# A change to a kernel

A Trainium2 kernel in raw Bass. Each change is traced through the code before it is run; then its result is given, and at the end why.

## The inputs

From the reference program:

~~~python
D_MODEL = 2048
BATCH = 1
SEQ = 256
DEPTH = 1
CHUNK = 64
D_MIX = D_MODEL
HEAD_DIM = 128
LRU_HEADS = 6
D_LRU = LRU_HEADS * HEAD_DIM
CONV_A = 4
LRU_C = 8.0
CONV_GROUPS = 4
D_CONV = CONV_GROUPS * HEAD_DIM
CONV_B = 3
SB_HEADS = 6
D_SB = SB_HEADS * HEAD_DIM
Q_BLOCK = 128
IN_SPLIT_SIZES = (D_LRU, D_LRU, D_CONV, D_CONV, D_CONV, D_SB, D_SB, D_SB)
D_IN = 2 * D_LRU + 3 * D_CONV + 3 * D_SB
N_GROUPS = 4
EXPERTS_PER_GROUP = 8
N_EXPERTS = N_GROUPS * EXPERTS_PER_GROUP
TOP_K = 2
D_EXPERT = 512
ROW_BLOCK = 128
EPS = 1e-6
kernel_name = 'hymba_style_rglru_shortconv_stickbreak_hiermoe'
_drawn_inputs = setup_inputs
def setup_inputs(seed: int = 0) -> dict:
    key = jax.random.key(seed)
    ks = jax.random.split(key, 24)
    f32 = jnp.float32
    nrm = lambda k, shape, sc: jax.random.normal(k, shape, f32) * sc
    u = jax.random.uniform(ks[9], (DEPTH, D_LRU), f32, minval=0.9, maxval=0.999)
    sig = u ** (1.0 / LRU_C)
    lam = jnp.log(sig) - jnp.log1p(-sig)
    return {
        'x': jax.random.normal(ks[0], (BATCH, SEQ, D_MODEL), f32),
        'norm_mix': 1.0 + nrm(ks[1], (DEPTH, D_MODEL), 0.1),
        'w_in': nrm(ks[2], (DEPTH, D_MODEL, D_IN), D_MODEL ** -0.5),
        'conv_a_w': nrm(ks[3], (DEPTH, CONV_A, D_LRU), CONV_A ** -0.5),
        'conv_a_b': nrm(ks[4], (DEPTH, D_LRU), 0.02),
        'lru_wa': nrm(ks[5], (DEPTH, LRU_HEADS, HEAD_DIM, HEAD_DIM), HEAD_DIM ** -0.5),
        'lru_ba': nrm(ks[6], (DEPTH, D_LRU), 0.02),
        'lru_wx': nrm(ks[7], (DEPTH, LRU_HEADS, HEAD_DIM, HEAD_DIM), HEAD_DIM ** -0.5),
        'lru_bx': nrm(ks[8], (DEPTH, D_LRU), 0.02),
        'lru_lam': lam,
        'conv_b_w': nrm(ks[10], (DEPTH, CONV_B, D_CONV), CONV_B ** -0.5),
        'q_norm': 1.0 + nrm(ks[11], (DEPTH, HEAD_DIM), 0.1),
        'k_norm': 1.0 + nrm(ks[12], (DEPTH, HEAD_DIM), 0.1),
        'mix_norm': 1.0 + nrm(ks[13], (DEPTH, D_MIX), 0.1),
        'w_out': nrm(ks[14], (DEPTH, D_MIX, D_MODEL), D_MIX ** -0.5),
        'norm_ffn': 1.0 + nrm(ks[15], (DEPTH, D_MODEL), 0.1),
        'w_router_group': nrm(ks[16], (DEPTH, D_MODEL, N_GROUPS), D_MODEL ** -0.5),
        'b_router_group': nrm(ks[17], (DEPTH, N_GROUPS), 0.01),
        'w_router_expert': nrm(ks[18], (DEPTH, D_MODEL, N_EXPERTS), D_MODEL ** -0.5),
        'b_router_expert': nrm(ks[19], (DEPTH, N_EXPERTS), 0.01),
        'w_gate': nrm(ks[20], (DEPTH, N_EXPERTS, D_MODEL, D_EXPERT), D_MODEL ** -0.5),
        'w_up': nrm(ks[21], (DEPTH, N_EXPERTS, D_MODEL, D_EXPERT), D_MODEL ** -0.5),
        'w_down': nrm(ks[22], (DEPTH, N_EXPERTS, D_EXPERT, D_MODEL), D_EXPERT ** -0.5),
    }
def setup_inputs(seed=0):
    import zlib
    import numpy as np
    out = dict(_drawn_inputs(seed))
    spreads = {}
    factors = {'lru_ba': 8.0, 'lru_bx': 8.0, 'b_router_group': 8.0, 'b_router_expert': 4.225}
    for name, (base, spread) in spreads.items():
        noise = np.random.default_rng([zlib.crc32(name.encode()), seed]).standard_normal(out[name].shape)
        drawn = base * np.exp(spread * noise) if base else spread * noise
        out[name] = __import__('jax').numpy.asarray(drawn.astype(out[name].dtype))
    for name, factor in factors.items():
        out[name] = (out[name] * factor).astype(out[name].dtype)
    return out
~~~

## The kernel

This version passes the check below. Parts that the changes do not touch are left out, as marked.

~~~python
from contextlib import ExitStack
import numpy as np
import concourse.bass as bass
from concourse import mybir
F32 = mybir.dt.float32
F32R = mybir.dt.float32r
BF16 = mybir.dt.bfloat16
I32 = mybir.dt.int32
ALU = mybir.AluOpType
ACT = mybir.ActivationFunctionType
AX = mybir.AxisListType.X
P = 128
EPS = 1e-6
MASKED = -1e30
LRU_C = 8.0
def hymba_layer(nc, x, norm_mix, w_in, conv_a_w, conv_a_b, lru_wa, lru_ba, lru_wx, lru_bx, lru_lam,
                conv_b_w, q_norm, k_norm, mix_norm, w_out, norm_ffn, w_router_group, b_router_group,
                w_router_expert, b_router_expert, w_gate, w_up, w_down, out):
    _, SEQ, D = x.shape
    TILES = SEQ // P
    KC = D // P
# ... lines 22 to 25 left out
    NG = w_router_group.shape[2]
    NE = w_router_expert.shape[2]
    EG = NE // NG
    F = w_gate.shape[3]
    FC = F // P
    assert (TILES, KC, FC, HA, HB, HC) == (2, 16, 4, 6, 4, 6)
    PW = 256
    PIECE = KC * PW * 4
# ... lines 34 to 42 left out
    N_IN = len(order)
    N_OUT = D // PW
    N_MIX = N_IN + N_OUT
# ... lines 46 to 54 left out
    H = KC // 2
    DB = D // 4
# ... lines 57 to 60 left out
    w_gate_p = w_gate[0].rearrange("e (p c) f -> e p c f", c=KC)
    w_up_p = w_up[0].rearrange("e (p c) f -> e p c f", c=KC)
    w_down_p = w_down[0].rearrange("e (p c) n -> e p c n", c=FC)
    with ExitStack() as ctx:
        def sem(name):
            return ctx.enter_context(nc.semaphore(name))
        base = 16512
        def at(name, shape, dt, offset):
            return nc.alloc_sbuf_tensor_at(name, [P] + shape, dt, offset=base + offset)
        o_proj = 6 * PIECE + TILES * D * 4 + 2 * KC * SEQ * 4
        w_split = at("w_split", [4, 4, 2, PW], F32R, 4 * PIECE)
        w_hi, w_lo = w_split[:, :, :, 0, :], w_split[:, :, :, 1, :]
        ring_at = [(i - 1) % MIX_RING * PIECE for i in range(MIX_RING)] + [i * PIECE for i in (4, 5)] + [o_proj + 16 * SEQ * 4 + i * PIECE for i in range(2)]
        ring = [at(f"ring{i}", [KC * PW], F32, ring_at[i]) for i in range(MOE_RING)]
        twin = [at(f"twin{j}", [2 * KC * PW], F32, ring_at[i]) for j, i in enumerate((6, 1, 3, 4))]
        o = 6 * PIECE
        x_acc = at("x_acc", [TILES, D], F32, o)
        conv_a = at("conv_a", [HA, SEQ], F32, o)
        lru_u = at("lru_u", [HA, SEQ], F32, o + HA * SEQ * 4)
        o += TILES * D * 4
        hT = at("hT", [KC, 2, SEQ], F32R, o)
        hT_hi, hT_lo = hT[:, :, 0, :], hT[:, :, 1, :]
        y_parts = at("y_parts", [KC, 2, SEQ], F32R, o)
        y_hi, y_lo = y_parts[:, :, 0, :], y_parts[:, :, 1, :]
        x_exp = at("x_exp", [KC, QI * SLOTS], F32, o)
# ... lines 86 to 94 left out
        o += KC * SEQ * 4 - 8192
        starter = at("starter", [KC * PW], F32, o)
        y_item1 = at("y_item1", [DB], F32, o)
        give1 = at("give1", [TILES, P], F32, o + 2048)
        o += KC * SEQ * 4
        h_tok = at("h_tok", [TILES, D], F32, o)
        squares_x = at("squares_x", [TILES, D], F32, o + TILES * D * 4)
        proj = at("proj", [BLK_V, SEQ], F32, o)
        x2_perm = at("x2_perm", [TILES, KC, P], F32, o)
# ... lines 104 to 106 left out
        o += BLK_V * SEQ * 4
        v_tok = at("v_tok", [TILES, HC * P], F32, o)
        o += TILES * HC * P * 4
        temp = at("temp", [12, SEQ], F32, o)
        gain_rows = at("gain_rows", [P], F32, o)
        scores0 = at("scores0", [2, 2, TILES * P + P], F32, o)
        scores1 = at("scores1", [2, 2, TILES * P + P], F32, o + 6 * SEQ * 4)
# ... lines 114 to 131 stand in the diff
        fold = at("fold", [SLOTS], F32, o + 512)
        iota_s = at("iota_s", [SLOTS], F32, o + 640)
        prm_rows = at("prm_rows", [P], F32, o + 768)
        prm = at("prm", [96], F32, o + 1280)
        gain_ffn = at("gain_ffn", [KC], F32, o + 1664)
        b_rt = at("b_rt", [NG + NE], F32, o + 1728)
        desc = at("desc", [12], F32, o + 1888)
# ... lines 139 to 143 left out
        ssq = at("ssq", [TILES, 12], F32, o + 2432)
        sel_b = at("sel_b", [TILES, NE], BF16, o + 2528)
        squares = at("squares", [TILES, PW], F32, o + 2688)
        y_item0 = at("y_item0", [DB], F32, o + 2688)
        gain_mix = at("gain_mix", [KC], F32, o + 2688 + 2048)
        table_scratch = at("table_scratch", [8], F32, o + 2688 + 2112)
        give0 = at("give0", [TILES, P], F32, o + 2688 + 2144)
        assert base + o + 2688 + 2144 + 1024 <= 229344
# ... lines 152 to 157 left out
        R_Q, R_K = R_MIX + KC, R_MIX + KC + 1
        R_FFN = R_K + 1
        R_ALL = R_FFN + KC
# ... lines 161 to 166 left out
                       (R_MIX, mix_norm[0].rearrange("(h p) -> h p", p=P)),
                       (R_Q, q_norm), (R_K, k_norm), (R_FFN, norm_ffn[0].rearrange("(h p) -> h p", p=P))]
        PARS = 16 * len(prm_sources)
        ROUTER_PARS = 16 * 5
        banks = ctx.enter_context(nc.psum_tensor("banks", [P, 8, 512], F32))
        bank = [banks[:, i, :] for i in range(8)]
        AUX = 4
# ... lines 174 to 179 stand in the diff
        piece_in = [sem(f"piece_in{i}") for i in range(MOE_RING)]
        starter_in = sem("starter_in")
        consts_ready = sem("consts_ready")
        hi_ready, lo_ready = sem("hi_ready"), sem("lo_ready")
        quarter_used = sem("quarter_used")
        cross_out, proj_free = sem("cross_out"), sem("proj_free")
        aux_full, aux_free = sem("aux_full"), sem("aux_free")
        act_step, dve_step, pool_step = sem("act_step"), sem("dve_step"), sem("pool_step")
        ssq_ready, var_ready, std_ready = sem("ssq_ready"), sem("var_ready"), sem("std_ready")
# ... lines 189 to 202 left out
        u_ready, lru_out = sem("u_ready"), sem("lru_out")
        gelu_ready = sem("gelu_ready")
        cx_ready, yb_ready = sem("cx_ready"), sem("yb_ready")
        rstd_ready = sem("rstd_ready")
        y_sq, y_norm, y_split = sem("y_sq"), sem("y_norm"), sem("y_split")
        y_sq_last = sem("y_sq_last")
        y_hi_ready = sem("y_hi_ready")
# ... lines 210 to 219 stand in the diff
        silu_ready, hid_ready = sem("silu_ready"), sem("hid_ready")
        y_out_act, y_out_dve = sem("y_out_act"), sem("y_out_dve")
        comb_full, acc_done = sem("comb_full"), sem("acc_done")
        gath_full, gath_out = sem("gath_full"), sem("gath_out")
        chosen_made, pick_ready, pick_gate_ready = sem("chosen_made"), sem("pick_ready"), sem("pick_gate_ready")
        give_full, give_ready = sem("give_full"), sem("give_ready")
        MOE_ORDER = [6, 7] + [(N_MIX + i) % MIX_RING for i in range(MIX_RING)] + [4, 5]
        MIX_USES = [len(range(i, N_MIX, MIX_RING)) for i in range(MIX_RING)] + [0] * 4
# ... lines 228 to 254 left out
        def half_of(q, k, part, h):
# ... lines 256 to 260 left out
            return twin[twin_of(k, part)][:, h * KC * PW:(h + 1) * KC * PW]
# ... lines 262 to 283 left out
        def aux(u):
            return bank[AUX + u % 4]
        def main_part(n):
            return banks[:, 2 * (n % 2):2 * (n % 2) + 2, 0:PW]
        def cross_part(n):
            return banks[:, 2 * (n % 2):2 * (n % 2) + 2, PW:2 * PW]
        def proj_place(n):
# ... lines 291 to 293 left out
            return v_tok[:, :, c0:c0 + PW]
# ... lines 295 to 299 left out
        def _(sp):
            for t in range(TILES):
                sp.dma_start(x_acc[:, t, :], x_t[t]).then_inc(x_in[t], 16)
            sp.dma_start(gain_rows[0:KC, :], norm_mix[0].rearrange("(c p) -> c p", p=P)).then_inc(gain_in, 16)
# ... lines 304 to 307 left out
            def router_parameters():
                sp.dma_start(w_rt[:, :, 0:NG], w_router_group[0].rearrange("(c p) g -> p c g", p=P)).then_inc(router_in, 16)
                sp.dma_start(w_rt[:, :, NG:], w_router_expert[0].rearrange("(c p) g -> p c g", p=P)).then_inc(router_in, 16)
                sp.dma_start(b_rt[:, 0:NG], b_router_group.to_broadcast([P, NG])).then_inc(router_in, 16)
                sp.dma_start(b_rt[:, NG:], b_router_expert.to_broadcast([P, NE])).then_inc(router_in, 16)
                sp.dma_start(gain_ffn[:, :], norm_ffn[0].rearrange("(p c) -> p c", c=KC)).then_inc(router_in, 16)
                sp.wait_ge(hT_full, KC // 2)
                sp.dma_start(lru_w[:, 0], lru_wa[0].rearrange("h i j -> i h j")).then_inc(lru_in, 16)
                sp.dma_start(lru_w[:, 1], lru_wx[0].rearrange("h i j -> i h j")).then_inc(lru_in, 16)
            for n in range(N_MIX):
                if n >= MIX_RING:
                    sp.wait_ge(lo_ready, 4 * (n - MIX_RING) + 4)
                dst = ring[n % MIX_RING][:, :].rearrange("p (c n) -> p c n", c=KC)
                if n < N_IN:
                    src = w_in_p[:, :, order[n] * P:order[n] * P + PW]
                else:
                    src = w_out_p[:, :, (n - N_IN) * PW:(n - N_IN + 1) * PW]
# ... lines 325 to 334 left out
                if n == N_IN + 1:
                    sp.wait_ge(lru_out, 1)
                    for t in range(TILES):
                        sp.dma_start(x_acc[:, t, :], x_t[t]).then_inc(x_again, 16)
            def quad(q, n_extra=None):
                def item_pieces(k, e):
                    for i in range(PARTS):
# ... lines 342 to 344 left out
                        elif m < 6:
                            sp.wait_ge(lo_ready, 4 * (N_MIX - 6 + m) + 4)
                        elif m == 6:
                            sp.wait_ge(quarter_used, 4 * N_MIX - 2)
                        elif m <= STARTER:
                            sp.wait_ge(quarter_used, 4 * N_MIX)
# ... lines 351 to 356 left out
                def item_twins(k, e):
                    for part, whole in enumerate((w_gate_p, w_up_p, w_down_p)):
                        j = twin_of(k, part)
                        width = F if part < 2 else D
# ... lines 361 to 387 left out
            sp.wait_ge(table_ready, 1)
# ... lines 389 to 394 left out
            for b in range(8):
                t, n = b // 4, b % 4
                sp.wait_ge(acc_done, (NE - 1) * 8 + (b + 1))
                sp.dma_start(out_t[t][:, n * DB:(n + 1) * DB], x_acc[:, t, n * DB:(n + 1) * DB]).then_inc(out_done, 16)
            sp.wait_ge(out_done, 16 * 8)
        @block.gpsimd
        def _(pool):
            steps = [0]
            def ordered(ins):
                steps[0] += 1
                ins.then_inc(pool_step, 1)
# ... lines 406 to 413 stand in the diff
            pool.memset(ones_b[:, :], 1.0)
            pool.memset(before[:, :], 1.0)
            pool.iota(iota_s[:, :], [[1, SLOTS]], base=1, channel_multiplier=0,
                      allow_small_or_imprecise_dtypes=True)
            pool.iota(iota_e[:, 0:NE], [[1, NE]], base=0, channel_multiplier=0,
                      allow_small_or_imprecise_dtypes=True)
            pool.iota(iota_e[:, NE:NE + NX + QI], [[1, NX + QI]], base=0, channel_multiplier=0,
                      allow_small_or_imprecise_dtypes=True)
            ordered(pool.iota(desc[:, :], [[-1, 12]], base=12, channel_multiplier=0,
# ... lines 423 to 434 stand in the diff
                    ordered(pool.iota(table_scratch[:, 7:8], [[0, 1]], base=0, channel_multiplier=0,
                                      allow_small_or_imprecise_dtypes=True))
            pool.affine_select(out=before[:, :], in_=before[:, :], compare_op=ALU.is_gt, fill=0.0,
                               base=0, pattern=[[1, P]], channel_multiplier=-1).then_inc(consts_ready, 1)
            for t in range(TILES):
                pool.wait_ge(rstd1_ready, t + 1)
                for k in range(2, 4):
                    d = slice(k * D // 4, (k + 1) * D // 4)
                    pool.tensor_scalar(h_tok[:, t, d], x_acc[:, t, d], ssq[:, t, 2:3], None,
# ... lines 444 to 446 left out
            for j in range(HC):
                pool.wait_ge(proj_free, j + 1)
                b = BLK_Q + 2 * j
                square_blocks(temp[:, 2 * j:2 * j + 2, :], proj[:, b:b + 2, :], qk_sq)
            for b in range(HC // 2):
                z = scores[b][:, 0]
                pool.wait_ge(aux_free, U_Z + 2 * b + 2)
                for part in (z[:, :, 0:P], z[:, :, 2 * P:3 * P]):
                    ins = pool.affine_select(out=part, in_=part, compare_op=ALU.is_gt, fill=MASKED,
                                             base=0, pattern=[[0, 2], [-1, P]], channel_multiplier=1)
# ... lines 457 to 472 left out
            pool.wait_ge(proj_free, S_BG)
# ... lines 474 to 477 left out
            for k in range(N_OUT):
                pool.wait_ge(proj_free, N_IN + k + 1)
                rows = slice(k * PW // KC, (k + 1) * PW // KC)
                for t in range(TILES):
                    ins = pool.tensor_copy(x2_perm[:, t, :, rows].rearrange("p c k -> p k c"),
                                           x_acc[:, t, k * PW:(k + 1) * PW].rearrange("p (k c) -> p k c", c=KC))
                ins.then_inc(x2_perm_ready, 1)
        @block.scalar
        def _(act):
            steps = [0]
            def ordered(ins):
                steps[0] += 1
                ins.then_inc(act_step, 1)
                act.wait_ge(act_step, steps[0])
# ... lines 492 to 498 left out
            load_table(ACT.Sqrt)
            for t in range(TILES):
                act.wait_ge(x_in[t], 16)
                act.activation(squares_x[:, t, 0:HEAD_ACT[t]], x_acc[:, t, 0:HEAD_ACT[t]], ACT.Square,
                               accum_out=ssq[:, t, 4:5]).then_inc(ssq_ready, 1)
                act.wait_ge((head_sum, var_ready)[t], 1)
                act.activation(ssq[:, t, 2:3], ssq[:, t, 0:1], ACT.Sqrt, scale=1.0 / D,
                               bias=c_eps[:, 0:1]).then_inc((head_std, std_ready)[t], 1)
            act.wait_ge(rstd1_ready, 1)
            for k in range(2):
                d = slice(k * D // 4, (k + 1) * D // 4)
                act.activation(h_tok[:, 0, d], x_acc[:, 0, d], ACT.Copy, scale=ssq[:, 0, 2:3]).then_inc(h0_ready, 1)
            act.wait_ge(gain_full, 1)
            act.activation(gain_mix[:, :], bank[6][:, 0:KC], ACT.Copy).then_inc(gain_ready, 1)
            def hT_high(quarter):
                if quarter == 0:
                    act.wait_ge(gain_ready, 1)
                for j in (2 * quarter, 2 * quarter + 1):
                    act.wait_ge(hT_full, j + 1)
                    for c in range(2):
                        ins = act.activation(hT_hi[:, 2 * j + c, :], bank[j][:, c * SEQ:(c + 1) * SEQ], ACT.Copy,
# ... lines 520 to 527 left out
            def split_high(n, quarters=range(4)):
                if 0 in quarters and n > 0:
                    act.wait_ge(piece_in[n % MIX_RING], 16 * (n // MIX_RING + 1))
                for k in quarters:
# ... lines 532 to 537 left out
                    src = ring[n % MIX_RING][:, kk * 4 * PW:(kk + 1) * 4 * PW].rearrange("p (c n) -> p c n", c=4)
# ... lines 539 to 590 left out
                act.wait_ge(quarter_used, 4 * (N_IN - 1) + k + 1)
                for need, a, b in Y_RUNS[Y_ORDER[k]]:
                    act.wait_ge(y_norm, need)
                    moved = 4 * (k - Y_ORDER[k])
                    ins = act.activation(y_hi[:, a + moved:b + moved, :], proj[:, y_block(a):y_block(a) + b - a, :], ACT.Copy)
                ins.then_inc(y_hi_ready, 1)
            def after_residual(k):
# ... lines 598 to 604 stand in the diff
            def transposed_x2(k):
                act.wait_ge(x2T_full, k + 1)
# ... lines 607 to 612 stand in the diff
            rstd_a, rstd_b = proj[:, BLK_XA:BLK_XA + HA, :], proj[:, BLK_CG:BLK_CG + HB, :]
            rstd_c = proj[:, BLK_K:BLK_K + HC, :]
            for n in range(N_MIX):
                if n == N_IN:
                    split_high(n, range(1, 3))
                    y_split_high(1)
                    empty_projection(n - 1)
# ... lines 620 to 663 left out
                if n == 16:
# ... lines 665 to 667 left out
                    act.activation(conv_a[:, :, :], conv_a[:, :, :], ACT.Sqrt).then_inc(root_ready, 1)
                if n == 17:
                    for b in range(HC // 2):
                        attention_out(b)
                    act.wait_ge(proj_free, S_XB)
# ... lines 673 to 685 left out
                if n == N_IN:
                    y_split_high(2)
                    norm_log(range(U_YB + 1, U_END), rstd_b[:, 2:])
                    norm_exp(range(U_YB + 1, U_END), rstd_b[:, 2:])
                    y_split_high(3)
                    load_table(ACT.Sqrt)
                if n > N_IN:
                    after_residual(n - N_IN - 1)
                if n > N_IN + 1:
                    transposed_x2(n - N_IN - 2)
# ... lines 696 to 703 stand in the diff
            act.wait_ge(sub_ready, 2)
            act.activation(small[:, TILES * NG:2 * TILES * NG], small[:, TILES * NG:2 * TILES * NG], ACT.Exp).then_inc(e_ready, 1)
            load_table(ACT.Silu)
            def item_step(q, k):
                i = q * QI + k
                begins = first_quad(q) and k == 0
                act.wait_ge(piece_used, i * PARTS + half_order(q).index((0, 1)) + 1)
# ... lines 711 to 725 left out
                act.activation(y_item[k % 2][0:P // 2, :], b_down[0:P // 2, :], ACT.Copy).then_inc(y_out_act, 1)
# ... lines 727 to 737 left out
            act.wait_ge(table_ready, 1)
# ... lines 739 to 744 left out
        def _(dve):
            steps = [0]
            def ordered(ins):
                steps[0] += 1
                ins.then_inc(dve_step, 1)
                dve.wait_ge(dve_step, steps[0])
            def token_rstd(round_):
                dve.wait_ge(std_ready, round_)
# ... lines 753 to 761 stand in the diff
                r, w = ssq[:, t, 2:3], ssq[:, t, 3:4]
                ordered(dve.scalar_tensor_tensor(squares_x[:, t, HEAD_ACT[t]:], x_acc[:, t, HEAD_ACT[t]:], 1.0,
                                                 x_acc[:, t, HEAD_ACT[t]:], ALU.mult, ALU.mult, accum_out=part[:, 1:2]))
                dve.wait_ge(ssq_ready, t + 1)
                dve.tensor_tensor(total, part[:, 0:1], part[:, 1:2], ALU.add).then_inc((head_sum, var_ready)[t], 1)
                dve.wait_ge((head_sum, var_ready)[t], 1)
                ordered(dve.tensor_scalar(var, total, 1.0 / D, EPS, ALU.mult, ALU.add))
                dve.wait_ge((head_std, std_ready)[t], 1)
# ... lines 770 to 772 left out
                dve.scalar_tensor_tensor(r, w, 1.5, r, ALU.add, ALU.mult).then_inc(rstd1_ready, 1)
                dve.wait_ge(rstd1_ready, t + 1)
            for k in range(2):
                d = slice(k * D // 4, (k + 1) * D // 4)
                dve.tensor_scalar(h_tok[:, 1, d], x_acc[:, 1, d], ssq[:, 1, 2:3], None, ALU.mult).then_inc(h1_ready, 1)
            def hT_low(quarter):
                if quarter == 0:
                    dve.wait_ge(gain_ready, 1)
                for j in (2 * quarter, 2 * quarter + 1):
                    dve.wait_ge(hT_hi_ready, j + 1)
                    for c in range(2):
                        ins = dve.scalar_tensor_tensor(hT_lo[:, 2 * j + c, :], bank[j][:, c * SEQ:(c + 1) * SEQ],
# ... lines 785 to 787 left out
            def softplus_lam():
                dve.wait_ge(lam_exp, 1)
                e_, s_, s2 = lru_t[:, 1, :], lru_t[:, 0, :], lru_t[:, 2, :]
                ordered(dve.tensor_scalar(s_, e_, 2.0, None, ALU.add))
# ... lines 792 to 795 left out
                for k in range(8, 0, -1):
                    ordered(dve.scalar_tensor_tensor(lru_c[:, :], lru_c[:, :], 1.0 / (2 * k + 1), s2, ALU.add, ALU.mult))
                ordered(dve.scalar_tensor_tensor(lru_c[:, :], lru_c[:, :], 1.0, s_, ALU.add, ALU.mult))
                ordered(dve.tensor_scalar(s2, prm[:, R_LAM:R_LAM + HA], -1.0, 0.0, ALU.mult, ALU.max))
                ordered(dve.scalar_tensor_tensor(lru_c[:, :], lru_c[:, :], 2.0, s2, ALU.mult, ALU.add))
                ordered(dve.tensor_scalar(lru_c[:, :], lru_c[:, :], 2 * LRU_C, None, ALU.mult))
            def split_low(n, quarters=range(4)):
                for k in quarters:
# ... lines 804 to 808 left out
                    src = ring[n % MIX_RING][:, kk * 4 * PW:(kk + 1) * 4 * PW].rearrange("p (c n) -> p c n", c=4)
                    dve.tensor_tensor(w_lo[:, k], src, w_hi[:, k].bitcast(F32), ALU.subtract).then_inc(lo_ready, 1)
            def add_projection(n):
                dve.wait_ge(cross_out, n + 1)
                dve.tensor_tensor(proj_place(n), proj_place(n), main_part(n), ALU.add).then_inc(proj_free, 1)
# ... lines 814 to 822 left out
            def causal_conv(dst, src, taps, tap_col, bias_col, heads, dst0, src0):
                for h in heads:
                    d, s = dst[:, dst0 + h, :], src[:, src0 + h, :]
                    last = tap_col(taps - 1, h)
                    if bias_col is None:
                        ins = dve.tensor_scalar(d, s, prm[:, last:last + 1], None, ALU.mult)
                    else:
                        ins = dve.tensor_scalar(d, s, prm[:, last:last + 1],
                                                prm[:, bias_col + h:bias_col + h + 1], ALU.mult, ALU.add)
                for back in range(1, taps):
                    ordered(ins)
                    for h in heads:
                        d, s = dst[:, dst0 + h, :], src[:, src0 + h, :]
                        w = tap_col(taps - 1 - back, h)
                        ins = dve.scalar_tensor_tensor(d[:, back:], s[:, 0:SEQ - back], prm[:, w:w + 1],
                                                       d[:, back:], ALU.mult, ALU.add)
                return ins
            def conv_a_heads(j):
                dve.wait_ge(proj_free, S_XA + j + 1)
                causal_conv(conv_a, proj, CONV_A, lambda j, h: R_CA + j * HA + h, R_CAB, range(2 * j, 2 * j + 2), 0,
                            BLK_XA).then_inc(conv_ready, 1)
            def stick(b):
                z, t = scores[b][:, 0], scores[b][:, 1]
                dve.wait_ge(ln_ready, b + 1)
                ordered(dve.scalar_tensor_tensor(t, z, 0.0, t, ALU.max, ALU.add))
                for h in range(2):
                    for a, e in ((0, P), (P, 3 * P)):
                        back = t[:, h, a:e][:, ::-1]
                        ins = dve.tensor_tensor_scan(back, back, back, 0.0, ALU.add, ALU.max)
                ordered(ins)
                dve.tensor_tensor(t, z, t, ALU.subtract).then_inc(logw_ready, 1)
            def normalise_y(pairs, done, rstd, first, chunk0):
                for j in range(pairs):
                    dve.wait_ge(rstd_ready, HC + done + j + 1)
                    for b in range(2):
                        blk, c = first + 2 * j + b, chunk0 + 2 * j + b
# ... lines 859 to 869 left out
            def gated_conv(j):
                dve.wait_ge(proj_free, S_BG + 1 + j)
# ... lines 872 to 874 left out
            def residual(k):
# ... lines 876 to 878 left out
                dst = x_acc[:, :, k * PW:(k + 1) * PW]
                ordered(dve.tensor_tensor(dst, dst, main_part(N_IN + k), ALU.add))
                dve.tensor_tensor(dst, dst, cross_part(N_IN + k), ALU.add).then_inc(proj_free, 1)
            y_, w_ = proj[:, BLK_XA:BLK_XA + HA, :], conv_a[:, :, :]
            for n in range(N_MIX):
# ... lines 884 to 916 left out
                if n == 15:
# ... lines 918 to 920 left out
                    dve.scalar_tensor_tensor(w_, w_, 1.0, y_, ALU.add, ALU.mult).then_inc(expm1_ready, 1)
                if n == 17:
                    dve.wait_ge(u_ready, 1)
                    for h in range(HA):
                        ins = dve.tensor_tensor_scan(proj[:, BLK_XA + h, :], lru_a[:, h, :], lru_u[:, h, :], 0.0,
                                                     ALU.mult, ALU.add)
# ... lines 927 to 936 left out
                    normalise_y(HA // 2, HC // 2, BLK_XA, BLK_GA, 0)
                if n == N_IN:
                    normalise_y(1, (HC + HA) // 2, BLK_CG, BLK_BG, HA)
                    split_low(n, range(3, 4))
                    y_split_low(2)
                    normalise_y(1, (HC + HA) // 2 + 1, BLK_CG + 2, BLK_BG + 2, HA + 2)
# ... lines 943 to 956 stand in the diff
                n = int(np.prod(shape))
                v = small[:, small_at[0]:small_at[0] + n]
                small_at[0] += n
                assert small_at[0] <= small.shape[1]
                if len(shape) == 2:
                    return v.rearrange("p (a b) -> p a b", a=shape[0])
# ... lines 963 to 965 left out
            g_exp = small[:, 0:TT * NG].rearrange("p (t g) -> p t g", t=TT)
            e_exp = small[:, TT * NG:2 * TT * NG].rearrange("p (t g) -> p t g", t=TT)
            lg = take(TT, NG + NE)
            g_one, t4 = take(TT, NG), take(TT, NG)
            g_max, g_mark, pg = take(TT, 1), take(TT, 1), take(TT, 1)
            m1, m2, mark = take(TT, NG), take(TT, NG), take(TT, NG)
            weight1, weight2 = take(TT, NG), take(TT, NG)
            one1, one2, t8 = take(TT, NG, EG), take(TT, NG, EG), take(TT, NG, EG)
            rest, sel = take(TT, NG, EG), take(TT, NG, EG)
            cnt, excl, incl = take(NE), take(NE), take(NE)
            ntab = take(2 + NX + QI)
            lg_g, lg_e = lg[:, :, 0:NG], lg[:, :, NG:].rearrange("p t (g j) -> p t g j", g=NG)
            def over_g(a):
                return a.to_broadcast([P, TT, NG])
            def over_e(a):
                return a.unsqueeze(3).to_broadcast([P, TT, NG, EG])
            desc_g = desc[:, 0:NG].unsqueeze(1).to_broadcast([P, TT, NG])
            desc_e = desc[:, 0:EG].unsqueeze(1).unsqueeze(1).to_broadcast([P, TT, NG, EG])
# ... lines 984 to 990 stand in the diff
            ordered(dve.tensor_reduce(m1, lg_e, AX, ALU.max))
            dve.tensor_tensor(g_exp, lg_g, over_g(g_max), ALU.subtract).then_inc(sub_ready, 1)
            dve.tensor_tensor(t4, lg_g, over_g(g_max), ALU.is_equal)
            ordered(dve.tensor_tensor(t8, lg_e, over_e(m1), ALU.is_equal))
            dve.tensor_tensor(t4, t4, desc_g, ALU.mult)
            ordered(dve.tensor_tensor(t8, t8, desc_e, ALU.mult))
            dve.tensor_reduce(g_mark, t4, AX, ALU.max)
            ordered(dve.tensor_reduce(mark, t8, AX, ALU.max))
            dve.tensor_tensor(g_one, t4, over_g(g_mark), ALU.is_equal)
            ordered(dve.tensor_tensor(one1, t8, over_e(mark), ALU.is_equal))
            ordered(dve.scalar_tensor_tensor(rest, one1, MASKED, lg_e, ALU.mult, ALU.add))
            ordered(dve.tensor_reduce(m2, rest, AX, ALU.max))
# ... lines 1003 to 1005 left out
            ordered(dve.tensor_reduce(mark, t8, AX, ALU.max))
            ordered(dve.tensor_tensor(one2, t8, over_e(mark), ALU.is_equal))
            ordered(dve.tensor_tensor(t8, one1, one2, ALU.add))
            dve.tensor_tensor(sel_b[:, :, :].rearrange("p t (g j) -> p t g j", g=NG), t8, over_e(g_one),
                              ALU.mult).then_inc(sel_ready, 1)
            dve.tensor_tensor(sel, t8, over_e(g_one), ALU.mult)
            dve.wait_ge(e_ready, 2)
            dve.tensor_reduce(pg, g_exp, AX, ALU.add)
            ordered(dve.tensor_scalar(weight1, e_exp, 1.0, None, ALU.add))
            dve.reciprocal(pg, pg)
# ... lines 1016 to 1022 stand in the diff
                r = rank_item[:, :, bass.ds(q * QI, QI)]
                for t in range(TILES):
                    ins = dve.tensor_tensor(chosen[:, t], r[:, t].unsqueeze(2).to_broadcast([P, QI, SLOTS]),
                                            iota_s[:, :].unsqueeze(1).to_broadcast([P, QI, SLOTS]), ALU.is_equal)
                ins.then_inc(chosen_made, 1)
                dve.wait_ge(chosen_made, mark)
                for t in range(TILES):
                    ins = dve.tensor_scalar(pick[:, t], chosen[:, t], ssq[:, t, 2:3], None, ALU.mult)
                ins.then_inc(pick_ready, 1)
            def choose_gates(q):
                g = gate_item[:, :, bass.ds(q * QI, QI)]
                for t in range(TILES):
                    ins = dve.tensor_tensor(pick_gate[:, t], chosen[:, t],
# ... lines 1036 to 1041 stand in the diff
            ordered(dve.tensor_tensor(one2, one2, over_e(weight2), ALU.mult))
            ordered(dve.tensor_tensor(one1, one1, one2, ALU.add))
            ordered(dve.tensor_tensor(gate_item[:, :, 0:NE].rearrange("p t (g j) -> p t g j", g=NG), over_e(g_one),
                                      one1, ALU.mult))
            choose_gates(0)
            M = NX + QI
            it = iota_e[:, NE:NE + M]
            by_item = it.unsqueeze(2).to_broadcast([P, M, NE])
            def by_expert(a):
# ... lines 1051 to 1056 stand in the diff
                ordered(dve.tensor_copy(excl, incl))
                ordered(dve.tensor_tensor_scan(incl, excl, excl, 0.0, ALU.add, ALU.max))
                ordered(dve.tensor_tensor(excl, incl, excl, ALU.subtract))
                dve.tensor_tensor(mt, by_item, by_expert(excl), ALU.is_ge)
                ordered(dve.tensor_tensor(cr, by_item, by_expert(incl), ALU.is_lt))
                ordered(dve.tensor_tensor(mt, mt, cr, ALU.mult))
            def fill_table():
                ordered(dve.tensor_tensor(cr, mt, by_expert(iota_e[:, 0:NE]), ALU.mult))
                dve.tensor_reduce(ntab[:, 2:2 + M], cr, AX, ALU.add)
                ordered(dve.tensor_copy(ntab[:, 0:1], incl[:, NE - 1:NE]))
                ordered(dve.tensor_scalar(ntab[:, 1:2], ntab[:, 0:1], 0.0, float(QUADS - 1), ALU.is_gt, ALU.add))
                for k in range(1, XQ):
                    ordered(dve.scalar_tensor_tensor(ntab[:, 1:2], ntab[:, 0:1], float(QI * k), ntab[:, 1:2],
                                                     ALU.is_gt, ALU.add))
                dve.tensor_copy(tab[:, :], ntab[:, 0:2 + NX]).then_inc(table_ready, 1)
            def rank_further_items(t):
                ordered(dve.tensor_tensor(cr, by_item, by_expert(excl), ALU.subtract))
                ordered(dve.tensor_scalar(cr, cr, -float(SLOTS), -float(SLOTS), ALU.mult, ALU.add))
                ordered(dve.tensor_tensor(cr, cr, by_expert(rank_item[:, t, 0:NE]), ALU.add))
                ordered(dve.tensor_tensor(cr, cr, mt, ALU.mult))
                ordered(dve.tensor_reduce(rank_item[:, t, NE:NE + M], cr, AX, ALU.add))
                ordered(dve.tensor_tensor(cr, mt, by_expert(gate_item[:, t, 0:NE]), ALU.mult))
                ordered(dve.tensor_reduce(gate_item[:, t, NE:NE + M], cr, AX, ALU.add))
# ... lines 1080 to 1089 left out
            def accumulate(i, t):
                for n in range(4):
                    dve.wait_ge(comb_full, i * 8 + (4 * t + n + 1))
                    dst = x_acc[:, t, n * DB:(n + 1) * DB]
                    dve.tensor_tensor(dst, dst, b_comb[n][:, :], ALU.add).then_inc(acc_done, 1)
            def item_step(q, k, further_quad=False):
# ... lines 1096 to 1113 left out
                dve.tensor_copy(y_item[k % 2][P // 2:P, :], b_down[P // 2:P, :]).then_inc(y_out_dve, 1)
# ... lines 1115 to 1149 left out
        def _(pe):
            def keep_clock(scratch, n):
                for _ in range(n):
                    pe.matmul(scratch[:, 0:P], ident[:, :], ident[:, :], start=True, stop=True)
            pe.wait_ge(consts_ready, 2)
            keep_clock(bank[7], 14)
            pe.wait_ge(gain_in, 16)
            pe.transpose(bank[6][:, 0:KC], gain_rows[0:KC, :], ident[0:KC, 0:KC]).then_inc(gain_full, 1)
            def transpose_h(t, k):
# ... lines 1159 to 1162 left out
                for j in (2 * k, 2 * k + 1):
                    for c in range(2):
                        ins = pe.transpose(bank[j][:, c * SEQ + t * P:c * SEQ + (t + 1) * P],
# ... lines 1166 to 1168 left out
            for k in range(2):
                transpose_h(0, k)
                keep_clock(bank[7], 2)
# ... lines 1172 to 1174 left out
            def piece(n, parity, kind):
                if not (isinstance(n, int) and n < 2):
                    pe.wait_ge(proj_free, n - 1)
                for k in range(4):
# ... lines 1179 to 1190 left out
                    for cc in range(4):
                        c = 4 * k + cc
                        for b in range(2):
                            dst = bank[2 * parity + b]
# ... lines 1195 to 1197 left out
                            pe.matmul(dst[:, 0:2 * PW], stationary[:, 0, cols], moving.rearrange("p s n -> p (s n)"),
                                      start=(k == 0 and cc == 0), stop=False)
                            ins = pe.matmul(dst[:, PW:2 * PW], stationary[:, 1, cols], moving[:, 0, :],
                                            start=False, stop=(k == 3 and cc == 3))
                    ins.then_inc(quarter_used, 1)
            def pieces(first, last, kind):
                with pe.Fori(first, last, 2) as n:
                    piece(n, first % 2, kind)
                    piece(n + 1, (first + 1) % 2, kind)
# ... lines 1207 to 1210 left out
            def sums(u, squares):
                for b in range(2):
                    ins = pe.matmul(use(u)[:, b * SEQ:(b + 1) * SEQ], ones[:, :], squares[:, b, :], start=True, stop=True)
# ... lines 1214 to 1284 left out
                ins.then_inc(aux_full, 1)
            pieces(17, 19, "w")
            for j in range(HC // 2):
                pe.wait_ge(y_sq, j + 1)
                sums(U_YC + j, proj[:, BLK_K + 2 * j:BLK_K + 2 * j + 2, :])
            piece(19, 1, "w")
            for j in range(HA // 2):
# ... lines 1292 to 1298 stand in the diff
                    pe.wait_ge(aux_free, U_END)
                if k >= 2:
                    pe.wait_ge(x2T_ready, k - 1)
                for c in range(2):
                    for t in range(TILES):
                        ins = pe.transpose(bank[AUX + k % 2][:, c * SEQ + t * P:c * SEQ + (t + 1) * P],
                                           x_acc[:, t, (2 * k + c) * P:(2 * k + c + 1) * P], ident[:, :])
                ins.then_inc(x2T_full, 1)
# ... lines 1307 to 1316 stand in the diff
                if k >= 1:
                    transpose_x2(k - 1)
                if k >= 2:
                    logits(k - 2)
# ... lines 1321 to 1339 stand in the diff
            def landed(q, k, part, h):
                if first_quad(q):
                    m = first_piece(k, part, h)
                    if begun(m):
                        pe.wait_ge(starter_in, 16)
                    else:
# ... lines 1346 to 1359 left out
            def gather(q, blocks=range(4), further_quad=False):
                if first_quad(q):
                    pe.wait_ge(x2_perm_ready, N_OUT)
# ... lines 1363 to 1373 left out
            def item_step(q, k, further_quad=False):
# ... lines 1375 to 1385 left out
                for step, (part, h) in enumerate(half_order(q)):
# ... lines 1387 to 1393 left out
                    for cc in range(H):
# ... lines 1395 to 1398 left out
                        ins = pe.matmul(dst[SLOTS * j:SLOTS * (j + 1), :], x_exp[:, c, cols],
                                        weights[:, cc * F:(cc + 1) * F], start=(c < 4), stop=(c >= KC - 4))
# ... lines 1401 to 1427 left out
                if ends:
                    keep_clock(b_up, 3)
# ... lines 1430 to 1432 left out
                for h in range(2):
                    weights = half_of(q, k, 2, h)
                    if ends and h == 1:
                        keep_clock(b_up, 6)
                    landed(q, k, 2, h)
                    for ff in range(FC // 2):
                        f = h * (FC // 2) + ff
                        for n in range(4):
                            ins = pe.matmul(b_down[SLOTS * n:SLOTS * (n + 1), :], hidT[:, f, :],
                                            weights[:, ff * D + n * DB:ff * D + (n + 1) * DB],
# ... lines 1443 to 1464 left out
            pe.wait_ge(table_ready, 1)
# ... lines 1466 to 1486 left out
~~~

## The check

Each version is built for the chip and then run in the instruction-level simulator with its race detector on. The run must end, and the outputs must be finite and agree with the reference within bounds. A version can fail by a data race, a semaphore race, a deadlock, NaN or inf, wrong values, a read of memory that it has not written, or a refusal by the build. The simulator fills memory that was never written with NaN and refuses most reads of bytes that still belong to an earlier tile. The race detector takes semaphore waits and drains, with what follows from them, as order. Queue order serves between TensorE's matmuls and transposes, except in the row-tile case below; on another engine it does not order a compute instruction's write after an earlier compute instruction's read, whatever the distance. It also counts as data races, when nothing orders them, two engines on one PSUM bank and 32-partition quadrant, reads included; two matmuls from different row tiles of one tiling mode into one bank and quadrant; and two Pool instructions in which different Q7 cores both read or both write the same 16 partitions, the cores being counted from each operand's start partition. A wait on an engine's compute instruction covers its earlier compute instructions. Most reads of SBUF or PSUM bytes last written under another tensor's name are refused, padding included.

## Change 1, to the kernel above

~~~diff
--- before.py
+++ after.py
@@ -114,18 +114,14 @@
         x2T = at("x2T", [2, 2, SEQ], F32, o + 6 * SEQ * 4)
         cross = at("cross", [NX + QI, NE], F32, o + 6 * SEQ * 4)
         match = at("match", [NX + QI, NE], F32, o + 6 * SEQ * 4 + (NX + QI) * NE * 4)
-        logitsT = at("logitsT", [SEQ], F32, o + 6 * SEQ * 4 + 4 * SEQ * 4)
         chosen = at("chosen", [TILES, QI, SLOTS], F32, o + 6 * SEQ * 4 + 5 * SEQ * 4)
         assert 2 * (NX + QI) * NE <= 5 * SEQ
         o += 12 * SEQ * 4
         ident = at("ident", [P], F32, o)
         ones = at("ones", [P], F32, o + 512)
         NR = NG + NE
-        HALF = P // 2
-        w_rt_all = at("w_rt", [(KC - 1) * NR + HALF], F32, o + 1024)
-        w_rt = w_rt_all[:, 0:KC * NR].rearrange("p (c g) -> p c g", c=KC)
+        w_rt = at("w_rt", [KC, NR], F32, o + 1024)
         small = at("small", [592], F32, o + 1024)
-        fold_halves = at("fold_halves", [NR], F32, o + 1024 + KC * NR * 4 + P)
         o += 1024 + KC * NR * 4 + P + 160
         before = at("before", [P], BF16, o)
         ones_b = at("ones_b", [P], BF16, o + 256)
@@ -174,6 +170,7 @@
         HEAD_ACT = (D // 2, D // 2 + D // 8)
         b_gate, b_up, b_fold = bank[0], bank[1], bank[2]
         b_down = bank[3]
+        b_logits = [bank[AUX + 2], bank[AUX + 3]]
         b_gath, b_up_fold, b_comb = [bank[4], bank[5]], bank[4], bank[4:8]
         x_in, par_in, router_in = [sem(f"x_in{t}") for t in range(TILES)], sem("par_in"), sem("router_in")
         lru_in, x_again, out_done = sem("lru_in"), sem("x_again"), sem("out_done")
@@ -210,10 +207,9 @@
         ssq2_ready = sem("ssq2_ready")
         x2_perm_ready = sem("x2_perm_ready")
         x2T_full, x2T_ready, x2T_used = sem("x2T_full"), sem("x2T_ready"), sem("x2T_used")
-        logitsT_full, logitsT_ready = sem("logitsT_full"), sem("logitsT_ready")
         logits_full, e_ready, sub_ready = sem("logits_full"), sem("e_ready"), sem("sub_ready")
         sel_ready, rank_full = sem("sel_ready"), sem("rank_full")
-        table_ready = sem("table_ready")
+        count_ready, table_ready = sem("count_ready"), sem("table_ready")
         piece_used = sem("piece_used")
         gate_folded, fold_full, further_done = sem("gate_folded"), sem("fold_full"), sem("further_done")
         gate_out, up_out = sem("gate_out"), sem("up_out")
@@ -406,8 +402,6 @@
                 pool.wait_ge(pool_step, steps[0])
             pool.memset(ident[:, :], 0.0)
             pool.memset(fold[:, :], 0.0)
-            pool.memset(fold_halves[:, :], 0.0)
-            pool.memset(w_rt_all[:, KC * NR:], 0.0)
             pool.memset(c_eps[:, :], EPS)
             pool.memset(prm_rows[:, :], 0.0).then_inc(consts_ready, 1)
             pool.memset(ones[:, :], 1.0)
@@ -423,12 +417,7 @@
                               allow_small_or_imprecise_dtypes=True))
             pool.affine_select(out=ident[:, :], in_=ident[:, :], compare_op=ALU.not_equal, fill=1.0,
                                base=0, pattern=[[-1, P]], channel_multiplier=1)
-            pool.affine_select(out=fold_halves[:, :], in_=fold_halves[:, :], compare_op=ALU.not_equal, fill=1.0,
-                               base=0, pattern=[[-1, NR]], channel_multiplier=1)
             for j in range(P // SLOTS):
-                if j == 1:
-                    pool.affine_select(out=fold_halves[:, :], in_=fold_halves[:, :], compare_op=ALU.not_equal, fill=1.0,
-                                       base=-HALF, pattern=[[-1, NR]], channel_multiplier=1)
                 pool.affine_select(out=fold[:, :], in_=fold[:, :], compare_op=ALU.not_equal, fill=1.0,
                                    base=-SLOTS * j, pattern=[[-1, SLOTS]], channel_multiplier=1)
                 if j + 1 < P // SLOTS:
@@ -598,7 +587,7 @@
                 act.wait_ge(proj_free, N_IN + k + 1)
                 if k > 0:
                     act.wait_ge(ssq2_ready, k)
-                for t in range(TILES):
+                for t in range(TILES if k < N_OUT - 1 else 1):
                     ins = act.activation(squares[:, t, :], x_acc[:, t, k * PW:(k + 1) * PW], ACT.Square,
                                          accum_out=ssq[:, t, 4 + k:5 + k])
                 ins.then_inc(ssq2_ready, 1)
@@ -607,6 +596,9 @@
                 if k >= 2:
                     act.wait_ge(x2T_used, k - 1)
                 for c in range(2):
+                    if k == N_OUT - 1 and c == 1:
+                        act.wait_ge(var_ready, 2)
+                        act.activation(ssq[:, :, 2:3], ssq[:, :, 1:2], ACT.Sqrt).then_inc(std_ready, 1)
                     ins = act.activation(x2T[:, k % 2, c, :], bank[AUX + k % 2][:, c * SEQ:(c + 1) * SEQ], ACT.Copy,
                                          scale=prm[:, R_FFN + 2 * k + c:R_FFN + 2 * k + c + 1])
                 ins.then_inc(x2T_ready, 1)
@@ -696,8 +688,6 @@
             transposed_x2(N_OUT - 2)
             after_residual(N_OUT - 1)
             transposed_x2(N_OUT - 1)
-            act.wait_ge(var_ready, 2)
-            act.activation(ssq[:, :, 2:3], ssq[:, :, 1:2], ACT.Sqrt).then_inc(std_ready, 1)
             load_table(ACT.Exp)
             act.wait_ge(sub_ready, 1)
             act.activation(small[:, 0:TILES * NG], small[:, 0:TILES * NG], ACT.Exp).then_inc(e_ready, 1)
@@ -753,9 +743,8 @@
                 r, v, w = ssq[:, :, 2:3], ssq[:, :, 1:2], ssq[:, :, 3:4]
                 ordered(dve.reciprocal(r, r))
                 ordered(dve.tensor_tensor(w, r, r, ALU.mult))
-                ordered(dve.tensor_tensor(w, w, v, ALU.mult))
-                ordered(dve.tensor_scalar(w, w, -0.5, 1.5, ALU.mult, ALU.add))
-                ordered(dve.tensor_tensor(r, r, w, ALU.mult))
+                ordered(dve.scalar_tensor_tensor(w, w, -0.5, v, ALU.mult, ALU.mult))
+                ordered(dve.scalar_tensor_tensor(r, w, 1.5, r, ALU.add, ALU.mult))
             for t in range(TILES):
                 dve.wait_ge(x_in[t], 16)
                 part, total, var = ssq[:, t, 4:6], ssq[:, t, 0:1], ssq[:, t, 1:2]
@@ -943,14 +932,19 @@
                     y_split_low(3)
                 if n > N_IN:
                     residual(n - N_IN - 1)
+            dve.wait_ge(ssq2_ready, N_OUT - 1)
+            ordered(dve.tensor_reduce(ssq[:, :, 0:1], ssq[:, :, 4:4 + N_OUT - 1], AX, ALU.add))
+            ordered(dve.tensor_scalar(ssq[:, :, 0:1], ssq[:, :, 0:1], 1.0 / D, EPS, ALU.mult, ALU.add))
             residual(N_OUT - 1)
+            last = x_acc[:, 1, (N_OUT - 1) * PW:N_OUT * PW]
+            dve.wait_ge(proj_free, N_MIX)
+            ordered(dve.scalar_tensor_tensor(squares[:, 1, :], last, 1.0, last, ALU.mult, ALU.mult,
+                                             accum_out=ssq[:, 1, 3 + N_OUT:4 + N_OUT]))
             dve.wait_ge(ssq2_ready, N_OUT)
-            ordered(dve.tensor_reduce(ssq[:, :, 0:1], ssq[:, :, 4:4 + N_OUT], AX, ALU.add))
-            dve.tensor_scalar(ssq[:, :, 1:2], ssq[:, :, 0:1], 1.0 / D, EPS, ALU.mult, ALU.add).then_inc(var_ready, 1)
+            dve.scalar_tensor_tensor(ssq[:, :, 1:2], ssq[:, :, 3 + N_OUT:4 + N_OUT], 1.0 / D, ssq[:, :, 0:1],
+                                     ALU.mult, ALU.add).then_inc(var_ready, 1)
             dve.wait_ge(var_ready, 2)
             token_rstd(2)
-            dve.wait_ge(logitsT_full, 1)
-            dve.tensor_copy(logitsT[:, :], bank[AUX + 2][:, 0:SEQ]).then_inc(logitsT_ready, 1)
             TT = TILES
             small_at = [TT * (NG + NG)]
             def take(*shape):
@@ -984,7 +978,7 @@
             dve.wait_ge(logits_full, 1)
             dve.wait_ge(router_in, ROUTER_PARS)
             for t in range(TILES):
-                ins = dve.scalar_tensor_tensor(lg[:, t], bank[AUX + 3][:, t * (NG + NE):(t + 1) * (NG + NE)],
+                ins = dve.scalar_tensor_tensor(lg[:, t], b_logits[t][:, 0:NR],
                                                ssq[:, t, 2:3], b_rt[:, :], ALU.mult, ALU.add)
             ordered(ins)
             dve.tensor_reduce(g_max, lg_g, AX, ALU.max)
@@ -1016,7 +1010,6 @@
             ordered(dve.reciprocal(weight1, weight1))
             ranks = rank_item[:, :, 0:NE]
             dve.wait_ge(rank_full, 1)
-            dve.tensor_copy(cnt, bank[5][:, TT * NE:(TT + 1) * NE])
             ordered(dve.scalar_tensor_tensor(ranks, bank[5][:, 0:TT * NE].rearrange("p (t e) -> p t e", t=TT), 1.0,
                                              sel.rearrange("p t g j -> p t (g j)"), ALU.add, ALU.mult))
             def choose(q, mark):
@@ -1036,6 +1029,7 @@
                                             g[:, t].unsqueeze(2).to_broadcast([P, QI, SLOTS]), ALU.mult)
                 ins.then_inc(pick_gate_ready, 1)
             choose(0, 1)
+            dve.tensor_copy(cnt, bank[5][:, TT * NE:(TT + 1) * NE]).then_inc(count_ready, 1)
             ordered(dve.tensor_tensor(weight1, weight1, over_g(pg), ALU.mult))
             dve.tensor_tensor(weight2, weight1, e_exp, ALU.mult)
             ordered(dve.tensor_tensor(one1, one1, over_e(weight1), ALU.mult))
@@ -1051,6 +1045,7 @@
                 return a.unsqueeze(1).to_broadcast([P, M, NE])
             mt, cr = match[:, :, :], cross[:, :, :]
             def count_further_items():
+                dve.wait_ge(count_ready, 1)
                 ordered(dve.tensor_scalar(incl, cnt, float(SLOTS), None, ALU.is_gt))
                 for k in range(2, SEQ // SLOTS):
                     ordered(dve.scalar_tensor_tensor(incl, cnt, float(SLOTS * k), incl, ALU.is_gt, ALU.add))
@@ -1292,7 +1287,6 @@
                 pe.wait_ge(y_sq, HC // 2 + j + 1)
                 sums(U_YA + j, proj[:, BLK_XA + 2 * j:BLK_XA + 2 * j + 2, :])
             piece(20, 0, "w")
-            logits_bank = bank[AUX + 2]
             def transpose_x2(k):
                 pe.wait_ge(proj_free, N_IN + k + 1)
                 if k == 0:
@@ -1307,10 +1301,10 @@
             def logits(k):
                 pe.wait_ge(x2T_ready, k + 1)
                 for c in range(2):
-                    first = (2 * k + c) * NR
-                    ins = pe.matmul(logits_bank[HALF * c:HALF * (c + 1), 0:SEQ], w_rt_all[:, first:first + HALF],
-                                    x2T[:, k % 2, c, :], start=(k == 0), stop=(k == N_OUT - 1))
-                ins.then_inc(x2T_used if k < N_OUT - 1 else logitsT_full, 1)
+                    for t in range(TILES):
+                        ins = pe.matmul(b_logits[t][:, 0:NR], x2T[:, k % 2, c, t * P:(t + 1) * P], w_rt[:, 2 * k + c, :],
+                                        start=(k == 0 and c == 0), stop=(k == N_OUT - 1 and c == 1))
+                ins.then_inc(x2T_used if k < N_OUT - 1 else logits_full, 1)
             pe.wait_ge(router_in, ROUTER_PARS)
             for k in range(N_OUT):
                 piece(N_IN + k, (N_IN + k) % 2, "y")
@@ -1321,19 +1315,14 @@
             transpose_x2(N_OUT - 1)
             logits(N_OUT - 2)
             logits(N_OUT - 1)
-            pe.wait_ge(logitsT_ready, 1)
-            for t in range(TILES):
-                ins = pe.matmul(bank[AUX + 3][:, t * NR:(t + 1) * NR], logitsT[:, t * P:(t + 1) * P],
-                                fold_halves[:, :], start=True, stop=True)
-            ins.then_inc(logits_full, 1)
-            keep_clock(bank[0], 20)
+            keep_clock(bank[0], 18)
             pe.wait_ge(sel_ready, 1)
             pe.matmul(bank[5][:, 0:NE], before[:, :], sel_b[:, 0, :], start=True, stop=True)
             pe.matmul(bank[5][:, NE:2 * NE], ones_b[:, :], sel_b[:, 0, :], start=True, stop=False)
             pe.matmul(bank[5][:, NE:2 * NE], before[:, :], sel_b[:, 1, :], start=False, stop=True)
             pe.matmul(bank[5][:, 2 * NE:3 * NE], ones_b[:, :], sel_b[:, 0, :], start=True, stop=False)
             pe.matmul(bank[5][:, 2 * NE:3 * NE], ones_b[:, :], sel_b[:, 1, :], start=False, stop=True).then_inc(rank_full, 1)
-            keep_clock(bank[0], 10)
+            keep_clock(bank[0], 5)
             def outputs_written(i):
                 pe.wait_ge(y_out_act, i)
                 pe.wait_ge(y_out_dve, i)
~~~

### Trace

1. The diff, hunk by hunk.
 - SBUF: `logitsT`, `w_rt_all` and `fold_halves` go. `w_rt` becomes a plain `[KC, NR]` at o + 1024.
 - `b_logits = [bank[AUX + 2], bank[AUX + 3]]`, which is banks 6 and 7.
 - Semaphores: `logitsT_full` and `logitsT_ready` go, `count_ready` comes.
 - Pool: two memsets and two selects go.
 - ScalarE: at k = 7 only t = 0 is squared, and the Sqrt of column 1 moves inside `transposed_x2(7)`.
 - VectorE: `token_rstd` is fused, the sum of squares is split in two, and the last t = 1 square is done here.
 - VectorE: `lg` is read from two banks. The copy of `cnt` from bank 5 moves behind `choose(0, 1)`, with a wait on `count_ready`.
 - TensorE: logits are computed directly as [tokens, 36]; `keep_clock` counts are 18 and 5.

2. SBUF. With NR = 36 and KC = 16, `w_rt` takes 16·36·4 = 2304 bytes, while o still advances by 1024 + 2304 + 128 + 160. `small` takes 592·4 = 2368 bytes from the same start and stays below that advance. The two router DMAs write columns 0:4 and 4:36 of every chunk, so each `w_rt[:, 2 * k + c, :]` is wholly written once `pe.wait_ge(router_in, ROUTER_PARS)` passes. Nothing reads the removed padding in the printed lines.

3. Pool. Do the remaining selects lose an order? The `fold` and `ident` memsets stand before `ordered(pool.iota(desc...` , whose wait covers them. The `ordered(pool.iota(table_scratch...` between `fold` rounds stays. The removed selects touched only `fold_halves`. Closed.

4. Logits matmul. The stationary is `x2T[:, k % 2, c, t * P:(t + 1) * P]` (128 × 128), the moving operand is 128 × 36, and the output is 128 × 36 in bank 6 + t. At k = 0, c = 0 each bank gets its own start; the other 15 per bank add; stop is at k = 7, c = 1. The PSUM page of the Trainium skill says a `first_mm` clears only its own bank, so the two interleaved groups do not disturb each other. Product: x2T.T @ w_rt gives tokens by outputs, as `lg[:, t]` wants.

5. Is bank 7 free at `logits(0)`? It runs at loop k = 2, after `transpose_x2(0)` at k = 1, which has waited `aux_free, U_END`, covering the earlier users of all four aux banks. `x2T_used` still rises once per k for k = 0 to 6, and `logits_full` rises on the last matmul. The `lg` reader waits for it.

6. Does removing the `logitsT_ready` wait leave `keep_clock(bank[0], 18)` uncovered? N_IN is 5376 / 256 = 21 and N_MIX is 29, so the last piece, 28, used banks 0 and 1. `transpose_x2(7)` waits `proj_free` for 29, which `residual(7)` raises on its last read of those banks. Covered.

7. Sum of squares. VectorE waits `ssq2_ready` for 7, reduces columns 4 to 10, then scales and adds EPS into column 0. Could that wait be a cycle? `after_residual(6)` needs `proj_free` 28, raised by `residual(6)` in the loop trip n = 28, already issued before the wait. ScalarE then reaches `after_residual(7)` and waits 29, supplied by `residual(7)`. No cycle.
 The t = 1 square writes `squares[:, 1, :]` and column 11 after ssq2_ready ≥ 7; ScalarE writes only t = 0 meanwhile. With 8 reached, both column 11 entries are ready, and column 1 = c11/D + column 0, which is the same mean plus EPS.

8. The moved Sqrt. `var_ready` has 1 from the head's t = 1 and gets 2 after `ssq2_ready` 8. ScalarE has issued `after_residual(7)` before `transposed_x2(7)`, so 8 is reached without the step that waits. `std_ready` becomes 2 for `token_rstd(2)`. The Sqrt table was loaded at n = N_IN. Newton: w = (r²·−0.5)·v, r = (w + 1.5)·r, with the operations ordered. Values are unchanged.

9. The moved `cnt`. Before, `dve.tensor_copy(cnt, bank[5]...)` stood in front of the `ranks` operation, so every later VectorE signal covered it. Now the order on VectorE is: `ranks` with its `ordered` wait, `choose(0, 1)` with `ins.then_inc(pick_ready, 1)`, and only then `dve.tensor_copy(cnt, bank[5][:, TT * NE:(TT + 1) * NE]).then_inc(count_ready, 1)`. Who may write bank 5 next? `b_gath` is `[bank[4], bank[5]]`, and the gather for the first quad is what `pick` feeds.

10. Follow the signals. `pick_ready` = 1 promises the completion of `pick` and of earlier VectorE instructions. The copy stands after it and is not promised. `count_ready` is waited only in `count_further_items`, on VectorE. It is a new name, so none of the unchanged lines, the omitted gather lines included, can wait for it. TensorE can thus start the gather with blocks going to banks 4 and 5. The first use of each bank needs no `gath_out` from an earlier block. If bank 5 is written in block 1, that write is matched against VectorE's read of bank 5 columns 64:96 with no edge between them.

11. Could another signal cover it? `pick_gate_ready` does come later than the copy and would cover it, but `choose_gates(0)` is separate from `choose(0, 1)`, and its product multiplies by gates, which serves the combination rather than the gather. Lines 1363 to 1373 are left out, so the exact wait cannot be read. A short copy racing eight fp32 matmuls on bank 4 may win in time, yet the detector asks for order. The PSUM page also makes a TensorE write and a VectorE read of one bank and quadrant a collision whatever the columns.

12. Remaining: `cnt` has its own place in `small`, and the `count_ready` wait orders its read before `incl` is formed. Later writers of banks 6 and 7 come after `sel_ready`, which VectorE raises after reading `lg`.

13. Weighing. The arithmetic, banks 6 and 7, the Sqrt move and the semaphore counts all close. The bank 5 read behind `pick_ready` does not: the gather can write that bank while the copy of `cnt` is still unordered. The forecast is a data race on PSUM bank 5; the one doubt is an omitted gather wait that happens to cover the copy.

Verdict before the run: it fails with a data race (chance of passing: 27 in 100).

### Result

The version failed with a data race.

~~~text
PsumBankConflict: PSUM bank conflict (core 0): PE WRITE(banks) and the earlier DVE READ(banks) both use PSUM bank 5, partitions 0-31, and nothing orders them: the earlier instruction is DVE instruction #346 and engine PE is only synchronized with DVE instructions through #345.
Prior Instruction I-2338 : DVE TensorCopy out=[dt.float32@small_98_set+470:[[592, 128], [1, 32]]] in=[dt.float32@banks_set+2624:[[4096, 128], [1, 32]]]  update:S[count_ready]++1
Current Instruction I-5528 :  PE Matmult out=[dt.float32@banks_set+2560:[[4096, 128], [1, 128]]] in=[dt.float32@pick_72_set:[[256, 128], [1, 128]], dt.float32@x2_perm_82_set+512:[[4096, 128], [1, 128]]] start_tensor_calc=True stop_tensor_calc=False tile_size=(128, 128) tile_position=(0, 0) 
~~~

## Trying a fix

Steps 9 to 11 found it: DVE #346, I-2338, is the `cnt` copy reading bank 5 from column 64 (2624 − 2560). PE's order ends at #345, yet I-5528 writes that bank from `pick` and `x2_perm`. PE needs a wait for `count_ready` before it writes bank 5.

~~~diff
--- before.py
+++ after.py
@@ -1324,4 +1324,5 @@
             pe.matmul(bank[5][:, 2 * NE:3 * NE], ones_b[:, :], sel_b[:, 1, :], start=False, stop=True).then_inc(rank_full, 1)
             keep_clock(bank[0], 5)
+            pe.wait_ge(count_ready, 1)
             def outputs_written(i):
                 pe.wait_ge(y_out_act, i)
~~~

The wait on TensorE stands before every gather, so bank 5 is written only after the `cnt` copy, which stays behind `choose(0, 1)`. The copy needs only `rank_full` and earlier signals, all raised before this wait, so no cycle forms. `count_ready` rises once, and both waits ask for 1. What remains is a second fault hidden behind the first, for instance in a later use of the banks; steps 2 to 8 leave none visible. Chance of passing: 90 in 100.

The patched version passed the check.

The run confirms that a TensorE wait on `count_ready` orders the pair; nothing was run on a chip. The patch cures the fault and keeps the change, but also holds back writes to other banks, the gather's likely first block in bank 4 included, so the whole gather again waits for the copy as it did before the change; a wait before the first bank 5 write, in left-out lines, would suffice. The forecast's "only `rank_full` and earlier signals, all raised before this wait" is false: `choose(0, 1)` also waits for VectorE's own `chosen_made`, raised after `rank_full`.

## Why change 1 failed

The check decides the case: two engines on one PSUM bank and quadrant need an order between them, reads included. The PSUM page of the Trainium skill says the same, whatever the columns.

In the passing kernel the copy of `cnt` stood before `ranks`, so a wait on `pick_ready` covered it too.

On a chip an overlap raises `PSUM_COLLISION` and can corrupt the copy, but nothing fixes whether the short copy ends first (not run), so harm is possible and unsettled.

The trace in hindsight. The forecast was right. Steps 9 and 10 decided it, and they hold: `pick_ready` does not promise the later copy, and no printed TensorE line waits for `count_ready`. Step 10's "If bank 5 is written in block 1" and step 11's "eight fp32 matmuls on bank 4" rested on left-out gather lines. The failing run settles step 13's one doubt: no hidden wait covers the copy. The message's `x2_perm` offset 512 = 4·128 and bank 5 fit the second block of four chunks, which makes the eight likely without proving it. The patched version keeps the Sqrt move, the split sum of squares, the two logits banks and the moved copy, so together they pass the check.

To carry over. When a PSUM read moves behind the instruction whose semaphore releases another engine, check which later access to that bank by another engine, read or write, at any column in the quadrant, that earlier signal lets start. A new semaphore awaited only on the reader's own engine by itself gives the other engine no order; only a later signal of the reader's engine that the other engine waits for, directly or through another engine's waits and signals, or a barrier, can pass it on.
